# Intra-chunk GLA attention scores: per-chunk diagonal blocks on the tensor engine, and the causal masking that takes them out of PSUM

A Trainium2 kernel in raw Bass, reviewed for correctness before it was run.

## The reference

~~~python
import jax, jax.numpy as jnp
from jax import lax
import numpy as np
D_MODEL = 1024
BATCH = 1
SEQ = 2048
DEPTH = 1
CHUNK = 64
EPS = 1e-6
GLA_HEADS = 4
GLA_DK = 64
GLA_DV = 128
GLA_LOWRANK = 16
GLA_GATE_NORM = 16.0
GLA_QK = GLA_HEADS * GLA_DK
GLA_V = GLA_HEADS * GLA_DV
SWA_HEADS = 8
SWA_KV_HEADS = 2
SWA_HD = 64
SWA_WINDOW = 128
SWA_WIN_CHUNKS = max(1, SWA_WINDOW // CHUNK)
SWA_Q = SWA_HEADS * SWA_HD
SWA_KV = SWA_KV_HEADS * SWA_HD
MIX_WIDTH = GLA_V + SWA_Q
IN_SPLITS = (GLA_QK, GLA_QK, GLA_V, GLA_V, GLA_LOWRANK, SWA_Q, SWA_KV, SWA_KV)
IN_WIDTH = 2 * GLA_QK + 2 * GLA_V + GLA_LOWRANK + SWA_Q + 2 * SWA_KV
N_GROUPS = 4
EXP_PER_GROUP = 8
N_EXPERTS = N_GROUPS * EXP_PER_GROUP
TOP_K = 2
D_FF_EXPERT = 512
MOE_BLOCK = 256
kernel_name = "hymba_gla_swa_sink_hmoe_block"
def rms_norm(x, w):
    xf = x.astype(jnp.float32)
    y = xf * lax.rsqrt(jnp.mean(xf * xf, axis=-1, keepdims=True) + EPS)
    return (y * w.astype(jnp.float32)).astype(x.dtype)
def gla_chunked(q, k, v, log_a):
    B, S, H, dk = q.shape
    nC = S // CHUNK
    f32 = jnp.float32
    def to_chunks(t):
        return t.reshape(B, nC, CHUNK, H, t.shape[-1]).transpose(0, 3, 1, 2, 4).astype(f32)
    qc = to_chunks(q) * (dk ** -0.5)
    kc = to_chunks(k)
    vc = to_chunks(v)
    b = jnp.cumsum(to_chunks(log_a), axis=3)
    b_last = b[:, :, :, -1:]
    q_dec = qc * jnp.exp(b)
    k_inv = kc * jnp.exp(-b)
    k_end = kc * jnp.exp(b_last - b)
    causal = jnp.tril(jnp.ones((CHUNK, CHUNK), dtype=bool))
    att = jnp.einsum('bhnik,bhnjk->bhnij', q_dec, k_inv)
    att = jnp.where(causal, att, 0.0)
    o_intra = jnp.einsum('bhnij,bhnjv->bhniv', att, vc)
    d_state = jnp.einsum('bhnjk,bhnjv->bhnkv', k_end, vc)
    decay = jnp.exp(b_last[:, :, :, 0])
    def step(state, inp):
        dec, ds = inp
        return dec[..., None] * state + ds, state
    s0 = jnp.zeros((B, H, dk, vc.shape[-1]), f32)
    _, s_in = lax.scan(step, s0, (jnp.moveaxis(decay, 2, 0), jnp.moveaxis(d_state, 2, 0)))
    s_in = jnp.moveaxis(s_in, 0, 2)
    o_inter = jnp.einsum('bhnik,bhnkv->bhniv', q_dec, s_in)
    o = o_intra + o_inter
    return o.transpose(0, 2, 3, 1, 4).reshape(B, S, H, vc.shape[-1])
def swa_sink_alibi(q, k, v, sinks):
    B, S, Hq, d = q.shape
    Hkv = k.shape[2]
    R = Hq // Hkv
    nC = S // CHUNK
    W = SWA_WIN_CHUNKS
    qc = q.reshape(B, nC, CHUNK, Hkv, R, d)
    def band(t):
        tc = t.reshape(B, nC, CHUNK, Hkv, d)
        tp = jnp.pad(tc, ((0, 0), (W - 1, 0), (0, 0), (0, 0), (0, 0)))
        return jnp.concatenate([tp[:, w:w + nC] for w in range(W)], axis=2)
    kb = band(k)
    vb = band(v)
    s = jnp.einsum('bnigrd,bnjgd->bngrij', qc, kb, preferred_element_type=jnp.float32) * (d ** -0.5)
    i = jnp.arange(CHUNK)[:, None]
    j = jnp.arange(W * CHUNK)[None, :]
    dist = jnp.abs(i + (W - 1) * CHUNK - j).astype(jnp.float32)
    slopes = (2.0 ** (-8.0 * (jnp.arange(Hq, dtype=jnp.float32) + 1.0) / Hq)).reshape(Hkv, R)
    s = s - slopes[:, :, None, None] * dist
    valid = (jnp.arange(nC)[:, None] - (W - 1) + j // CHUNK) >= 0
    s = jnp.where(valid[None, :, None, None, None, :], s, -jnp.inf)
    sink = jnp.broadcast_to(sinks.astype(jnp.float32).reshape(1, 1, Hkv, R, 1, 1), s.shape[:-1] + (1,))
    p = jax.nn.softmax(jnp.concatenate([s, sink], axis=-1), axis=-1)[..., :-1]
    o = jnp.einsum('bngrij,bnjgd->bnigrd', p.astype(v.dtype), vb)
    return o.reshape(B, S, Hq * d)
def token_mixer(u, w_in, b_in, gla_w_a2, gla_b_a2, gla_norm_w, swa_sinks, w_out):
    B, S, _ = u.shape
    z = u @ w_in + b_in
    points = [int(p) for p in np.cumsum(IN_SPLITS)[:-1]]
    q_a, k_a, v_a, g_a, lr_a, q_b, k_b, v_b = jnp.split(z, points, axis=-1)
    log_a = jax.nn.log_sigmoid((lr_a @ gla_w_a2 + gla_b_a2).astype(jnp.float32)) / GLA_GATE_NORM
    o_a = gla_chunked(q_a.reshape(B, S, GLA_HEADS, GLA_DK), k_a.reshape(B, S, GLA_HEADS, GLA_DK),
                      v_a.reshape(B, S, GLA_HEADS, GLA_DV), log_a.reshape(B, S, GLA_HEADS, GLA_DK))
    o_a = o_a * lax.rsqrt(jnp.mean(o_a * o_a, axis=-1, keepdims=True) + EPS) * gla_norm_w.astype(jnp.float32)
    o_a = (o_a * jax.nn.silu(g_a.reshape(B, S, GLA_HEADS, GLA_DV).astype(jnp.float32)))
    o_a = o_a.reshape(B, S, GLA_V).astype(u.dtype)
    o_b = swa_sink_alibi(q_b.reshape(B, S, SWA_HEADS, SWA_HD), k_b.reshape(B, S, SWA_KV_HEADS, SWA_HD),
                         v_b.reshape(B, S, SWA_KV_HEADS, SWA_HD), swa_sinks).astype(u.dtype)
    return jnp.concatenate([o_a, o_b], axis=-1) @ w_out
def hier_moe(u, w_group, b_group, w_router, b_router, w_gate, w_up, w_down):
    B, S, D = u.shape
    T = B * S
    A = T * TOP_K
    hf = u.reshape(T, D)
    gp = jax.nn.softmax((hf @ w_group).astype(jnp.float32) + b_group.astype(jnp.float32), axis=-1)
    g_w, g_idx = lax.top_k(gp, 1)
    el = ((hf @ w_router).astype(jnp.float32) + b_router.astype(jnp.float32)).reshape(T, N_GROUPS, EXP_PER_GROUP)
    el = jnp.take_along_axis(el, g_idx[:, :, None], axis=1)[:, 0]
    e_val, e_idx = lax.top_k(el, TOP_K)
    gate = jax.nn.softmax(e_val, axis=-1) * g_w
    eid = (g_idx * EXP_PER_GROUP + e_idx).reshape(A)
    order = jnp.argsort(eid)
    eid_s = eid[order]
    tok_s = order // TOP_K
    gate_s = gate.reshape(A)[order]
    sizes = jnp.bincount(eid, length=N_EXPERTS)
    start = jnp.cumsum(sizes) - sizes
    psizes = (sizes + MOE_BLOCK - 1) // MOE_BLOCK * MOE_BLOCK
    pend = jnp.cumsum(psizes)
    pstart = pend - psizes
    dest = pstart[eid_s] + jnp.arange(A) - start[eid_s]
    n_blocks = -(-A // MOE_BLOCK) + N_EXPERTS
    x_pad = jnp.zeros((n_blocks * MOE_BLOCK, D), hf.dtype).at[dest].set(hf[tok_s])
    blk_e = jnp.minimum(jnp.searchsorted(pend, jnp.arange(n_blocks) * MOE_BLOCK, side='right'), N_EXPERTS - 1)
    def expert_block(args):
        xb, e = args
        return (jax.nn.silu(xb @ w_gate[e]) * (xb @ w_up[e])) @ w_down[e]
    y_pad = lax.map(expert_block, (x_pad.reshape(n_blocks, MOE_BLOCK, D), blk_e)).reshape(-1, D)
    y = y_pad[dest] * gate_s[:, None].astype(y_pad.dtype)
    out = jnp.zeros((T, D), y.dtype).at[tok_s].add(y)
    return out.reshape(B, S, D)
def setup_inputs(seed: int = 0) -> dict:
    key = jax.random.key(seed)
    ks = jax.random.split(key, 20)
    f32 = jnp.float32
    L, D = DEPTH, D_MODEL
    nrm = lambda k, shape, s: jax.random.normal(k, shape, f32) * s
    return {
        "x": jax.random.normal(ks[0], (BATCH, SEQ, D), f32),
        "norm1_w": 1.0 + nrm(ks[1], (L, D), 0.02),
        "w_in": nrm(ks[2], (L, D, IN_WIDTH), D ** -0.5),
        "b_in": nrm(ks[3], (L, IN_WIDTH), 0.01),
        "gla_w_a2": nrm(ks[4], (L, GLA_LOWRANK, GLA_QK), GLA_LOWRANK ** -0.5),
        "gla_b_a2": nrm(ks[5], (L, GLA_QK), 0.1),
        "gla_norm_w": 1.0 + nrm(ks[6], (L, GLA_DV), 0.02),
        "swa_sinks": nrm(ks[7], (L, SWA_HEADS), 0.5),
        "w_out": nrm(ks[8], (L, MIX_WIDTH, D), MIX_WIDTH ** -0.5),
        "norm2_w": 1.0 + nrm(ks[9], (L, D), 0.02),
        "w_group": nrm(ks[10], (L, D, N_GROUPS), D ** -0.5),
        "b_group": nrm(ks[11], (L, N_GROUPS), 0.01),
        "w_router": nrm(ks[12], (L, D, N_EXPERTS), D ** -0.5),
        "b_router": nrm(ks[13], (L, N_EXPERTS), 0.01),
        "w_gate": nrm(ks[14], (L, N_EXPERTS, D, D_FF_EXPERT), D ** -0.5),
        "w_up": nrm(ks[15], (L, N_EXPERTS, D, D_FF_EXPERT), D ** -0.5),
        "w_down": nrm(ks[16], (L, N_EXPERTS, D_FF_EXPERT, D), D_FF_EXPERT ** -0.5),
        "final_norm_w": 1.0 + nrm(ks[17], (D,), 0.02),
    }
def reference(x, norm1_w, w_in, b_in, gla_w_a2, gla_b_a2, gla_norm_w, swa_sinks, w_out, norm2_w,
              w_group, b_group, w_router, b_router, w_gate, w_up, w_down, final_norm_w):
    h = x
    for l in range(DEPTH):
        h = h + token_mixer(rms_norm(h, norm1_w[l]), w_in[l], b_in[l], gla_w_a2[l], gla_b_a2[l],
                            gla_norm_w[l], swa_sinks[l], w_out[l])
        h = h + hier_moe(rms_norm(h, norm2_w[l]), w_group[l], b_group[l], w_router[l], b_router[l],
                         w_gate[l], w_up[l], w_down[l])
    return rms_norm(h, final_norm_w)
_drawn_inputs = setup_inputs
def setup_inputs(seed=0):
    import zlib
    import numpy as np
    out = dict(_drawn_inputs(seed))
    spreads = {}
    factors = {'b_in': 2.802,
     'gla_norm_w': 3.571,
     'swa_sinks': 27.568,
     'b_group': 18.276,
     'b_router': 4.728,
     'final_norm_w': 8.285,
     'norm2_w': 3.578}
    for name, (base, spread) in spreads.items():
        noise = np.random.default_rng([zlib.crc32(name.encode()), seed]).standard_normal(out[name].shape)
        drawn = base * np.exp(spread * noise) if base else spread * noise
        out[name] = __import__('jax').numpy.asarray(drawn.astype(out[name].dtype))
    for name, factor in factors.items():
        out[name] = (out[name] * factor).astype(out[name].dtype)
    return out
~~~

## The kernel before

This version passed the check below.

Parts that the change does not touch are left out, as marked.

~~~python
from contextlib import ExitStack
import concourse.bass as bass
import numpy as np
from concourse import mybir
F32 = mybir.dt.float32
BF16 = mybir.dt.bfloat16
I32 = mybir.dt.int32
ALU = mybir.AluOpType
ACT = mybir.ActivationFunctionType
AX = mybir.AxisListType
P = 128
SEQ, D = 2048, 1024
NT = SEQ // P
KD = D // P
CHUNK = 64
EPS = 1e-6
HA, DK, DV, LOWRANK = 4, 64, 128, 16
HB, HD = 8, 64
WK = P + CHUNK
QKA, VA = HA * DK, HA * DV
NEG = -1.0e30
C_QK, C_V, C_G, C_LR, C_QB = 0, 2 * QKA, 2 * QKA + VA, 2 * QKA + 2 * VA, 2 * QKA + 2 * VA + LOWRANK
C_KB = C_QB + HB * HD
C_VB = C_KB + 2 * HD
IN_W = C_VB + 2 * HD
S_QB, S_KB, S_VB, S_LR = C_LR, C_LR + HB * HD, C_LR + HB * HD + 2 * HD, IN_W - LOWRANK
NG, EPG = 4, 8
NE = NG * EPG
NR = NG + NE
FF = 512
KF = FF // P
CAP = 256
MAIN = 160
NOV = 25
NSLOT = (NE + NOV) * CAP
TAIL = 32
SPARE = 2 * P
WIDTHS = (P, P + TAIL // 2, MAIN)
# ... lines 39 to 47 left out
CREDIT = 16
class Semaphores:
    def __init__(self, nc, ctx):
        self.made, self.nc, self.ctx = {}, nc, ctx
    def __call__(self, name):
        if name not in self.made:
            self.made[name] = self.ctx.enter_context(self.nc.semaphore(name))
        return self.made[name]
JOBS = [
    ("qk", 0, {"qk_ready": (1, 1)}), ("qdki", 1, {"qdkiT_ready": (1, 1)}),
    ("u2Ta", 2, {"u2T_ready": (2, 1)}), ("u2Tb", 2, {"u2T_ready": (2, 2)}),
    ("att0", 1, {"att_ready": (2, 1)}), ("att1", 1, {"att_ready": (2, 2)}),
    ("dS0", 1, {"Smid_ready": (1, 1)}),
    ("dS1", 1, {"S_ready": (1, 1)}), ("router", 2, {"logits_ready": (1, 1)}),
    ("v", 0, {"v_ready": (1, 1)}),
    ("pTp", 1, {"pT_ready": (3, 1)}), ("pTc0", 1, {"pT_ready": (3, 2)}),
    ("pTc1", 1, {"pT_ready": (3, 3)}), ("g", 0, {"g_ready": (1, 1)}),
    ("og0", 1, {"og_taken": (2, 1)}), ("og1", 1, {"og_taken": (2, 2)}),
    ("ob0", 1, {"ob_taken": (2, 1)}), ("ob1", 1, {"ob_taken": (2, 2)}),
    ("kv", 0, {"kblr_taken": (1, 1), "vb_ready": (1, 1)}), ("mixAT", 1, {"mixAT_taken": (1, 1)}),
    ("la", 0, {"ls_ready": (1, 1)}), ("qb", 0, {"qbT_ready": (1, 1)}),
    ("xTa", -1, {"uT_ready": (2, 2)}), ("xTb", -1, {"uT_ready": (2, 2)}),
    ("wo0", 1, {"h_ready": (2, 1)}), ("wo1", 1, {"h_ready": (2, 2)}),
    ("s0", 0, {"s_taken": (4, 1)}), ("s1", 0, {"s_taken": (4, 2)}),
    ("s2", 0, {"s_taken": (4, 3)}), ("s3", 0, {"s_taken": (4, 4)}),
    ("bb", 0, {"decays_ready": (1, 1)}), ("bl", 0, {"dec_ready": (1, 1)}),
]
INDEX = {name: k for k, (name, _, _) in enumerate(JOBS)}
def mixer(nc, sem, bank, A, C, scratch, ctx):
    def sb(name, shape, dt=F32):
        return ctx.enter_context(nc.sbuf_tensor(name, shape, dt))
    w_in = sb("w_in_sb", [P, KD, IN_W])
    w_out = sb("w_out_sb", [P, KD, D])
    b_tm = sb("b_tm", [P, C_LR + 2 * HD + LOWRANK])
    b_fm = sb("b_fm", [P, 5])
    norm1 = sb("norm1_sb", [P, KD])
    gnorm = sb("gnorm_sb", [P, DV])
    w_a2 = sb("w_a2_sb", [LOWRANK + 1, QKA])
    sinks = sb("sinks_sb", [P, HB])
    w_r = sb("w_r_sb", [P, KD, NR])
    b_r = sb("b_r_sb", [P, NR])
    alibi = sb("alibi", [P, HB, WK])
    cums = sb("cums", [P, 2, P])
    cind = sb("cind", [P, 2])
    causal = sb("causal", [P, P], I32)
    neghalf = sb("neghalf", [P, HA])
    x = sb("x_sb", [P, D])
    h = sb("h_sb", [P, 2, D])
    xT = sb("xT_in", [P, KD, P])
    ones = sb("ones_row", [P, P])
    diag = sb("rstd_diag", [P, P])
    v2 = sb("v2_sb", [P, D])
    junk = sb("junk", [P, D], BF16)
    uT = sb("uT", [P, KD, P])
    u2T = sb("u2T", [P, KD, P])
    ss = sb("ss", [P, 16])
    qk = sb("qk_sb", [P, 2 * QKA])
    v = sb("v_sb", [P, 2, VA])
    g = sb("g_sb", [P, VA])
    gm = sb("gm", [P, VA])
    lrT = sb("lrT", [LOWRANK + 1, P])
    ls = la_t = sb("la_t", [P, QKA])
    g_t = sb("g_t", [P, VA])
    E = sb("decays", [P, 3, QKA])
    dec = sb("dec", [P, 4])
    qd = sb("qd", [P, QKA])
    ki = sb("ki", [P, QKA])
    ke = sb("ke", [P, QKA])
    qdkiT = sb("qdkiT", [P, 4, P])
    attm = sb("attm", [P, HA, P])
    S = sb("S", [P, 2, 2, DV])
    Smid = sb("Smid", [P, 2, DV])
    mixA = sb("mixA", [P, VA])
    mixT = sb("mixT", [P, KD, P])
    qbT = sb("qbT", [P, 4, P])
    kb = sb("kb_sb", [P, 2, WK])
    vb = sb("vb_sb", [P, 2, 2 * HD + LOWRANK])
    vlo = sb("vlo", [CHUNK, 2 * HD])
    sc = sb("sc", [P, HB, WK])
    pp = g_t[:, :].rearrange("p (h j) -> p h j", h=HB)
# ... lines 128 to 134 left out
    def loads(sp):
# ... lines 136 to 154 left out
        for dst, src in [(sinks[:, :], A["swa_sinks"].to_broadcast([P, HB])),
                         (gnorm[:, :], A["gla_norm_w"].to_broadcast([P, DV])),
                         (cums[:, :, :], A["c_cums"]), (cind[:, :], A["c_cind"]),
                         (causal[:, :], A["c_causal"]),
                         (alibi[:, :, :], A["c_alibi"])]:
            sp.dma_start(dst, src).then_inc(sem("late_consts"), 16)
        sp.dma_start(w_out[:, 0:HA, :], A["w_out"][0, 0:VA, :].rearrange("(k p) n -> p k n", p=P)).then_inc(sem("w_out_loaded"), 16)
        for gg in range(2):
            rows = A["w_out"][0, VA + gg * 4 * HD:VA + (gg + 1) * 4 * HD, :]
            sp.dma_start(w_out[gg * HD:(gg + 1) * HD, HA:KD, :], rows.rearrange("(c p) n -> p c n", p=HD)).then_inc(sem("w_out_loaded"), 16)
        sp.dma_start(w_r[:, :, 0:NG], A["w_group"][0].rearrange("(k p) n -> p k n", p=P)).then_inc(sem("w_out_loaded"), 16)
        sp.dma_start(w_r[:, :, NG:NR], A["w_router"][0].rearrange("(k p) n -> p k n", p=P)).then_inc(sem("w_out_loaded"), 16)
# ... lines 167 to 178 left out
    FIRST, CONSTS, LATE, W_OUT = 5 * 16, 5 * 16, 6 * 16, 7 * 16
# ... lines 180 to 216 left out
    def pe_iter(pe, i, par):
        bk = {name: bank[k % 8] for k, (name, _, _) in enumerate(JOBS)}
        def on(name):
            k = INDEX[name]
            if not runs(k, i):
                return False
            for s, n in bank_free(k, i):
                wait(pe, s, n)
            return True
        def transposes(name, src, n):
            for c in range(n):
                m = pe.transpose(bk[name][:, c * P:(c + 1) * P], src(c), ident)
            m.then_inc(sem(name + "_done"), 1)
        def project(name, lo, hi, col=0, stop_inc=True):
            for k in range(KD):
                m = pe.matmul(bk[name][:, col:col + hi - lo], uT[:, k, :], w_in[:, k, lo:hi],
                              start=k == 0, stop=k == KD - 1)
            return m
        def project_T(name, lo, hi, col):
            for k in range(KD):
                m = pe.matmul(bk[name][0:hi - lo, col:col + P], w_in[:, k, lo:hi], uT[:, k, :],
                              start=k == 0, stop=k == KD - 1)
            return m
        def transpose_x(t):
            wait(pe, sem("diag_ready"), t + 1)
            pe.matmul(bk["xTa"][:, 0:P], ones[:, :], diag[:, :], start=True, stop=True).then_inc(sem("xTa_done"), 1)
        def wo(n, chunks):
            if chunks[0] == HA:
                if not on(f"wo{n}"):
                    return
                if isinstance(i, int) and i == 1 and n == 0:
                    wait(pe, sem("w_out_loaded"), W_OUT)
                wait(pe, sem("ob_taken"), 2 * i)
            elif not runs(INDEX["wo0"], i):
                return
            for k in chunks:
                if k == 0:
                    wait(pe, sem("mixAT_taken"), i)
                m = pe.matmul(bk[f"wo{n}"][:, :], mixT[:, k, :], w_out[:, k, n * 512:(n + 1) * 512],
                              start=k == HA, stop=k == HA - 1)
            if k == HA - 1:
                m.then_inc(sem("wo_done"), 1)
        if isinstance(i, int) and i == 0:
            transpose_x(0)
        if on("qk"):
            if isinstance(i, int) and i == 0:
                wait(pe, sem(f"w_in_loaded{C_QK}"), 16)
            wait(pe, sem("uT_ready"), 2 * i + 2)
            project("qk", C_QK, C_V).then_inc(sem("qk_done"), 1)
        if on("qdki"):
            wait(pe, sem("qdki_ready"), i)
            for c in range(2):
                pe.transpose(bk["qdki"][:, c * P:(c + 1) * P], qd[:, c * P:(c + 1) * P], ident)
            for c in range(2):
                m = pe.transpose(bk["qdki"][:, (2 + c) * P:(3 + c) * P], ki[:, c * P:(c + 1) * P], ident)
            m.then_inc(sem("qdki_done"), 1)
        if on("u2Ta"):
            wait(pe, sem("v2_ready"), i - 1)
            transposes("u2Ta", lambda c: v2[:, c * P:(c + 1) * P], 4)
        if on("u2Tb"):
            transposes("u2Tb", lambda c: v2[:, (4 + c) * P:(5 + c) * P], 4)
        if on("att0") and on("att1"):
            wait(pe, sem("qdkiT_ready"), i)
            for pr in range(2):
                for a in range(2):
                    r = slice(64 * a, 64 * a + 64)
                    m = pe.matmul(bk[f"att{a}"][:, pr * P:(pr + 1) * P], qdkiT[r, 2 + pr, :], qdkiT[r, pr, :],
                                  start=True, stop=True)
                    if pr == 1:
                        m.then_inc(sem("att_done"), 1)
        if runs(INDEX["dS0"], i):
            wait_apart(pe, rider, *bank_free(INDEX["dS0"], i), *bank_free(INDEX["dS1"], i), (sem("ke_ready"), i))
            for hh in range(HA):
                a, pr = hh % 2, hh // 2
                for c in range(2):
                    r = slice(64 * c, 64 * c + 64)
                    m = pe.matmul(bk[f"dS{c}"][64 * a:64 * a + 64, pr * DV:(pr + 1) * DV],
                                  ke[r, hh * DK:(hh + 1) * DK], v[r, 1 - par, hh * DV:(hh + 1) * DV],
                                  start=True, stop=True)
                    if hh == HA - 1:
                        m.then_inc(sem("dS_done"), 1)
        if on("v"):
            if isinstance(i, int) and i == 0:
                wait(pe, sem(f"w_in_loaded{C_V}"), 16)
            project("v", C_V, C_G).then_inc(sem("v_done"), 1)
        if on("router"):
            if isinstance(i, int):
                wait(pe, sem("w_out_loaded"), W_OUT)
            wait(pe, sem("u2T_ready"), 2 * (i - 2) + 2)
            for k in range(KD):
                m = pe.matmul(bk["router"][:, 0:NR], u2T[:, k, :], w_r[:, k, :], start=k == 0, stop=k == KD - 1)
            m.then_inc(sem("router_done"), 1)
        if on("pTp"):
            wait(pe, sem("p_ready"), 2 * i)
            transposes("pTp", lambda c: pp[:, 2 * c:2 * c + 2, :].rearrange("p h j -> p (h j)"), 4)
        for n in range(2):
            if on(f"pTc{n}"):
                transposes(f"pTc{n}", lambda c: sc[:, 4 * n + c, CHUNK:], 4)
        if on("g"):
            if isinstance(i, int) and i == 0:
                wait(pe, sem(f"w_in_loaded{C_G}"), 16)
            project("g", C_G, C_LR).then_inc(sem("g_done"), 1)
        if on("og0") and on("og1"):
            wait(pe, sem("att_ready"), 2 * (i - 1) + 2)
            wait(pe, sem("Smid_ready"), i)
            for hh in range(HA):
                pr, a = hh // 2, hh % 2
                pe.matmul(bk[f"og{a}"][:, pr * DV:(pr + 1) * DV], attm[:, hh, :], v[:, 1 - par, hh * DV:(hh + 1) * DV],
                          start=pr == 0, stop=False, skip_group_check=True)
            for pr in range(2):
                o = slice(pr * DV, (pr + 1) * DV)
                for a in range(2):
                    r = slice(64 * a, 64 * a + 64)
                    pe.matmul(bk[f"og{a}"][0:64, o], qdkiT[r, pr, 0:64], S[r, 1 - par, pr, :],
                              start=False, stop=True, skip_group_check=True)
                    m = pe.matmul(bk[f"og{a}"][64:128, o], qdkiT[r, pr, 64:128], Smid[r, pr, :],
                                  start=False, stop=True, skip_group_check=True)
                    if pr == 1:
                        m.then_inc(sem("og_done"), 1)
        if on("ob0") and on("ob1"):
# ... lines 337 to 339 left out
            for a in range(2):
                for gg in range(2):
                    m = pe.matmul(bk[f"ob{a}"][gg * HD:(gg + 1) * HD, 0:2 * P], vb[:, 1 - par, gg * HD:(gg + 1) * HD],
                                  pTc[:, 4 * gg + a:4 * gg + 4:2, :], start=True, stop=first_tile, skip_group_check=True)
                if first_tile:
                    m.then_inc(sem("ob_done"), 1)
            if not first_tile:
                for a in range(2):
                    r = slice(64 * a, 64 * a + 64)
                    for gg in range(2):
                        vp = vlo[:, gg * HD:(gg + 1) * HD] if a == 0 else vb[64:128, par, gg * HD:(gg + 1) * HD]
                        m = pe.matmul(bk[f"ob{a}"][gg * HD:(gg + 1) * HD, 0:2 * P], vp, pTp[r, 2 * gg:2 * gg + 2, :],
                                      start=False, stop=True, skip_group_check=True)
                    m.then_inc(sem("ob_done"), 1)
        if on("kv"):
# ... lines 355 to 359 left out
        if last:
            wo(0, range(HA, KD))
            wo(1, range(HA, KD))
        if on("mixAT"):
            wait(pe, sem("mixA_ready"), i)
            transposes("mixAT", lambda c: mixA[:, c * P:(c + 1) * P], 4)
        if on("qb"):
            if isinstance(i, int) and i == 0:
                wait(pe, sem("w_qb_loaded"), 16)
            for m_ in range(4):
                m = project_T("qb", S_QB + m_ * P, S_QB + (m_ + 1) * P, m_ * P)
                if m_ == 0:
                    on("la")
                    wait(pe, sem("vb_ready"), i + 1)
                    pe.transpose(bk["la"][0:LOWRANK, QKA:QKA + P], vb[:, par, 2 * HD:], ident).then_inc(sem("lrT_done"), 1)
                if m_ == 2:
                    wait(pe, sem("lrT_ready"), i + 1)
                    pe.matmul(bk["la"][:, 0:QKA], lrT[:, :], w_a2[:, :], start=True, stop=True).then_inc(sem("la_done"), 1)
            m.then_inc(sem("qb_done"), 1)
        if (not isinstance(i, int) or i + 1 < NT) and on("xTa"):
            transpose_x(i + 1)
        for n in range(2):
            wo(n, range(HA) if last else (*range(HA, KD), *range(HA)))
        for gg in range(2):
            if on(f"s{2 * gg}") and on(f"s{2 * gg + 1}"):
                wait(pe, sem("qbT_ready"), i + 1)
                wait(pe, sem("kb_ready"), i + 1)
                for m_ in range(2):
                    for a in range(2):
                        r = slice(64 * a, 64 * a + 64)
                        m = pe.matmul(bk[f"s{2 * gg + a}"][:, m_ * WK:(m_ + 1) * WK], qbT[r, 2 * gg + m_, :], kb[r, gg, :],
                                      start=True, stop=True)
                        if m_ == 1:
                            m.then_inc(sem("s_done"), 1)
        if on("bb"):
# ... lines 395 to 397 left out
            for n in range(2):
                m = pe.matmul(bk["bb"][:, n * QKA:(n + 1) * QKA], cums[:, n, :], ls[:, :], start=True, stop=True)
            m.then_inc(sem("bb_done"), 1)
        if on("bl"):
# ... lines 402 to 405 left out
    BK = {name: bank[k % 8] for k, (name, _, _) in enumerate(JOBS)}
    def act_iter(act, i, par):
# ... lines 408 to 415 left out
        if old:
# ... lines 417 to 420 left out
            for n, (name, dst) in enumerate((("pTp", pTp[:, :, :]), ("pTc0", pTc[:, 0:4, :]), ("pTc1", pTc[:, 4:8, :]))):
                wait(act, sem(name + "_done"), i)
                wait(act, sem("ob_done"), 2 * (i - 1))
                act.activation(dst.rearrange("p a b -> p (a b)"), BK[name][:, :], ACT.Copy).then_inc(sem("pT_ready"), 1)
        if not isinstance(i, int) or i + 1 < NT:
            wait(act, sem("rstd1_ready"), i + 1)
# ... lines 427 to 442 left out
        if new:
# ... lines 444 to 448 left out
            act.activation(kb[0:64, 0, CHUNK:], BK["kv"][0:64, 0:P], ACT.Identity, bias=b_fm[0:64, 4:5])\
                .then_inc(sem("kb_halves"), 1)
            act.activation(kb[64:128, 1, CHUNK:], BK["kv"][64:128, 0:P], ACT.Identity, bias=b_fm[64:128, 4:5])\
                .then_inc(sem("kblr_taken"), 1)
        if old:
            wait(act, sem("mixAT_done"), i)
            act.activation(mixT[:, 0:4, :].rearrange("p a b -> p (a b)"), BK["mixAT"][:, :], ACT.Copy)\
                .then_inc(sem("mixAT_taken"), 1)
        if new:
            wait(act, sem("lrT_done"), i + 1)
            wait(act, sem("la_done"), i)
            act.activation(lrT[0:LOWRANK, :], BK["la"][0:LOWRANK, QKA:QKA + P], ACT.Copy).then_inc(sem("lrT_ready"), 1)
            wait(act, sem("la_done"), i + 1)
            wait(act, sem("bl_done"), i)
            act.activation(la_t[:, :], BK["la"][:, 0:QKA], ACT.Abs).then_inc(sem("la_abs"), 1)
            act.wait_ge(sem("la_abs"), 2 * i + 1)
            act.activation(la_t[:, :], la_t[:, :], ACT.Exp, scale=-1.0).then_inc(sem("la_abs"), 1)
# ... lines 466 to 468 left out
            for n in range(4):
                m = act.activation(qbT[:, n, :], BK["qb"][:, n * P:(n + 1) * P], ACT.Identity, bias=b_fm[:, n:n + 1])
            m.then_inc(sem("qbT_ready"), 1)
            wait(act, sem("g_ready"), i + 1)
# ... lines 473 to 482 left out
        if new:
# ... lines 484 to 486 left out
            wait(act, sem("ke_ready"), i)
            act.activation(E[:, 0:2, :].rearrange("p a b -> p (a b)"), BK["bb"][:, :], ACT.Exp)
            act.activation(E[:, 2, :], BK["bb"][:, 0:QKA], ACT.Exp, scale=-1.0).then_inc(sem("decays_ready"), 1)
            wait(act, sem("bl_done"), i + 1)
            wait(act, sem("S_ready"), i)
            act.activation(dec[:, :], BK["bl"][:, 0:4], ACT.Exp).then_inc(sem("dec_ready"), 1)
            wait(act, sem("nm_ready"), i + 1)
            for hh in range(HB):
                act.activation(sc[:, hh, :], sc[:, hh, :], ACT.Exp, bias=nm[:, hh:hh + 1], accum_out=sums[:, hh:hh + 1])
            act.activation(esink, esink, ACT.Exp).then_inc(sem("exps_ready"), 1)
    def dve_iter(v_, i, par):
# ... lines 498 to 506 left out
        def spread_x(t):
# ... lines 508 to 510 left out
            for k in range(KD):
                m = dve.scalar_tensor_tensor(uT[:, k, :], xT[:, k, :], norm1[:, k:k + 1], BK["xTa"][:, 0:P], ALU.mult, ALU.mult)
                if k % 4 == 3:
                    m.then_inc(sem("uT_ready"), 1)
        if isinstance(i, int) and i == 0:
            dve.memset(ones[:, :], 1.0)
            dve.memset(nought[:, :], 0.0).then_inc(sem("filled"), 1)
            dve.memset(lrT[:, :], 1.0).then_inc(sem("filled"), 1)
            dve.memset(attm[:, :, :], 0.0).then_inc(sem("filled"), 1)
            dve.memset(S[:, 0, :, :], 0.0).then_inc(sem("filled"), 1)
            dve.memset(kb[:, :, 0:CHUNK], 0.0).then_inc(sem("filled"), 1)
            wait(v_, sem("first_consts"), FIRST)
            normalise_x(0)
            spread_x(0)
        if old:
# ... lines 526 to 528 left out
            dve.scalar_tensor_tensor(qd[:, :], qk[:, 0:QKA], DK ** -0.5, E[:, 0, :], ALU.mult, ALU.mult)
            dve.tensor_tensor(ki[:, :], qk[:, QKA:], E[:, 2, :], ALU.mult).then_inc(sem("qdki_ready"), 1)
            dve.tensor_tensor(ke[:, :], qk[:, QKA:], E[:, 1, :], ALU.mult).then_inc(sem("ke_ready"), 1)
            wait(v_, sem("exps_ready"), i)
            dve.tensor_tensor(den, sums, esink, ALU.add).then_inc(sem("den_steps"), 1)
            v_.wait_ge(sem("den_steps"), 2 * (i - 1) + 1)
            dve.reciprocal(rden, den).then_inc(sem("den_steps"), 1)
            v_.wait_ge(sem("den_steps"), 2 * (i - 1) + 2)
            wait(v_, sem("gm_ready"), i)
            for dst, lo, hi in ((pp[:, :, :], 0, CHUNK), (sc[:, :, CHUNK:], CHUNK, WK)):
                dve.tensor_tensor(dst, sc[:, :, lo:hi], rden.unsqueeze(2).to_broadcast([P, HB, hi - lo]), ALU.mult)\
                    .then_inc(sem("p_ready"), 1)
        if new:
            if isinstance(i, int) and i == 0:
                wait(v_, sem("b_qk_loaded"), 16)
            if not isinstance(i, int) or i >= 1:
                wait(v_, sem("s_done"), 4 * i)
                dve.tensor_copy(kb[:, :, 0:CHUNK], kb[:, :, P:WK])
            wait(v_, sem("qk_done"), i + 1)
            dve.tensor_tensor(qk[:, :], BK["qk"][:, :], b_tm[:, C_QK:C_V], ALU.add).then_inc(sem("qk_ready"), 1)
        if old2:
            for n, name in enumerate(("u2Ta", "u2Tb")):
                wait(v_, sem(name + "_done"), i - 1)
                wait(v_, sem("router_done"), i - 2)
                dve.tensor_tensor(u2T[:, 4 * n:4 * n + 4, :], BK[name][:, :].rearrange("p (a b) -> p a b", a=4),
                                  norm2[:, 4 * n:4 * n + 4].unsqueeze(2).to_broadcast([P, 4, P]), ALU.mult)\
                    .then_inc(sem("u2T_ready"), 1)
        if old:
            for a in range(2):
                if isinstance(i, int) and i == 1:
                    wait(v_, sem("filled"), 5)
                wait_apart(v_, rider, (sem("og_done"), 2 * (i - 1)),
                           (sem("att_done"), 2 * (i - 1) + a + 1))
                dve.copy_predicated(attm[:, a::2, :], causal[:, None, :].to_broadcast([P, 2, P]),
                                    BK[f"att{a}"][:, 0:2 * P].rearrange("p (a b) -> p a b", a=2))\
                    .then_inc(sem("att_ready"), 1)
        if old:
            wait(v_, sem("dS_done"), 2 * (i - 1) + 2)
            wait(v_, sem("dec_ready"), i)
            for pr in range(2):
                m = dve.scalar_tensor_tensor(Smid[:, pr, :], S[:, 1 - par, pr, :], dec[:, 2 * pr:2 * pr + 1],
                                             BK["dS0"][:, pr * DV:(pr + 1) * DV], ALU.mult, ALU.add)
            m.then_inc(sem("Smid_ready"), 1)
            v_.wait_ge(sem("Smid_ready"), i)
            for pr in range(2):
                m = dve.scalar_tensor_tensor(S[:, par, pr, :], Smid[:, pr, :], dec[:, 2 * pr + 1:2 * pr + 2],
                                             BK["dS1"][:, pr * DV:(pr + 1) * DV], ALU.mult, ALU.add)
            m.then_inc(sem("S_ready"), 1)
        if new:
            wait(v_, sem("v_done"), i + 1)
            if isinstance(i, int) and i == 0:
                wait(v_, sem("consts"), CONSTS)
            dve.tensor_tensor(v[:, par, :], BK["v"][:, :], b_tm[:, C_V:C_G], ALU.add).then_inc(sem("v_ready"), 1)
            if not isinstance(i, int) or i + 1 < NT:
                normalise_x(i + 1)
        if old2:
            wait(v_, sem("router_done"), i - 1)
            t = i - 2
            dst = logits[:, t, :] if isinstance(t, int) else logits[:, bass.ds(t, 1), :].rearrange("p o n -> p (o n)")
            dve.tensor_tensor(dst, BK["router"][:, 0:NR], b_r[:, :], ALU.add).then_inc(sem("logits_ready"), 1)
        if new:
            wait(v_, sem("g_done"), i + 1)
            wait(v_, sem("gm_ready"), i)
            dve.tensor_tensor(g[:, :], BK["g"][:, :], b_tm[:, C_G:C_LR], ALU.add).then_inc(sem("g_ready"), 1)
        if old:
            wait(v_, sem("rstdg_ready"), i)
            wait(v_, sem("mixAT_done"), i - 1)
            wait(v_, sem("gm_ready"), i)
            for a in range(2):
                dve.tensor_tensor(mixA[:, :].rearrange("p (a c b) -> p a c b", a=2, c=2)[:, :, a, :],
                                  BK[f"og{a}"][:, 0:2 * DV].rearrange("p (a b) -> p a b", a=2),
                                  ss[:, 12 + a:16:2].unsqueeze(2).to_broadcast([P, 2, DV]), ALU.mult)\
                    .then_inc(sem("og_taken"), 1)
            v_.wait_ge(sem("og_taken"), 2 * i)
            dve.tensor_tensor(mixA[:, :], mixA[:, :], gm[:, :], ALU.mult).then_inc(sem("mixA_ready"), 1)
        if new:
            wait(v_, sem("kblr_taken"), i + 1)
            wait(v_, sem("ob_done"), 2 * i)
            dve.tensor_tensor(vb[:, par, :], BK["kv"][:, P:2 * P + LOWRANK], b_tm_vb, ALU.add).then_inc(sem("vb_ready"), 1)
            if not isinstance(i, int) or i >= 1:
                dve.tensor_copy(vlo[:, :], vb[64:128, 1 - par, 0:2 * HD]).then_inc(sem("vlo_ready"), 1)
            wait(v_, sem("kb_halves"), i + 1)
            dve.tensor_copy(kb[64:128, 0, CHUNK:], kb[0:64, 0, CHUNK:])
            dve.tensor_copy(kb[0:64, 1, CHUNK:], kb[64:128, 1, CHUNK:]).then_inc(sem("kb_ready"), 1)
            wait(v_, sem("la_ln"), i + 1)
            dve.scalar_tensor_tensor(ls[:, :], BK["la"][:, 0:QKA], 0.0, la_t[:, :], ALU.min, ALU.subtract)\
                .then_inc(sem("ls_ready"), 1)
            if not isinstance(i, int) or i + 1 < NT:
                spread_x(i + 1)
        if old:
            wait(v_, sem("xr_loaded"), 16 * i)
            for n in range(2):
                wait(v_, sem("wo_done"), 2 * (i - 1) + n + 1)
                hs = h[:, 1 - par, n * 512:(n + 1) * 512]
                dve.tensor_tensor(hs, BK[f"wo{n}"][:, :], hs, ALU.add).then_inc(sem("h_ready"), 1)
        if new:
            wait(v_, sem("g_ln"), i + 1)
# ... lines 626 to 629 left out
            for n in range(4):
                wait(v_, sem("s_done"), 4 * i + n + 1)
                heads = slice(4 * (n // 2) + n % 2, 4 * (n // 2) + 4, 2)
                dve.scalar_tensor_tensor(sc[:, heads, :], BK[f"s{n}"][:, 0:2 * WK].rearrange("p (a b) -> p a b", a=2),
                                         HD ** -0.5, alibi[:, heads, :], ALU.mult, ALU.add).then_inc(sem("s_taken"), 1)
            v_.wait_ge(sem("s_taken"), 4 * i + 4)
            if isinstance(i, int) and i == 0:
                dve.memset(sc[:, :, 0:CHUNK], NEG).then_inc(sem("filled"), 1)
                v_.wait_ge(sem("filled"), 6)
            dve.tensor_reduce(m_, sc[:, :, :], AX.X, ALU.max).then_inc(sem("max_steps"), 1)
# ... lines 640 to 649 left out
    def pool_iter(po, i, par):
# ... lines 651 to 665 left out
        if old:
            rstd("ssg_ready", "rstdg_ready", "meang", 2 * i, i, ss[:, 4:8], ss[:, 12:16], HA, DV,
                 (sem("mixA_ready"), i - 1))
            rstd("ss2_ready", "rstd2_ready", "mean2", i, i, ss[:, 8:9], ss[:, 9:10], 1, D,
                 (sem("v2_ready"), i - 1))
        if new:
            if isinstance(i, int) and i == 0:
                wait(po, sem("late_consts"), LATE)
            wait(po, sem("mixA_ready"), i)
            wait(po, sem("sig_ready"), i + 1)
            pool.tensor_tensor(gm[:, :], g[:, :], g_t[:, :], ALU.mult).then_inc(sem("gm_step"), 1)
            po.wait_ge(sem("gm_step"), i + 1)
            pool.tensor_tensor(gm[:, :].rearrange("p (a b) -> p a b", a=HA), gm[:, :].rearrange("p (a b) -> p a b", a=HA),
                               gnorm[:, None, :].to_broadcast([P, HA, DV]), ALU.mult).then_inc(sem("gm_ready"), 1)
    return loads, act_loads, sp_iter, pe_iter, act_iter, dve_iter, pool_iter
def pipeline(eng, step):
    step(eng, 0, 0)
    step(eng, 1, 1)
    with eng.Fori(1, NT // 2) as pair:
        step(eng, 2 * pair, 0)
        step(eng, 2 * pair + 1, 1)
    step(eng, NT, 0)
    step(eng, NT + 1, 1)
def host_constants():
    i, j = np.arange(P)[None, :], np.arange(P)[:, None]
    same = (i // CHUNK) == (j // CHUNK)
    q, k = np.arange(P)[:, None], np.arange(P + CHUNK)[None, :]
    kpos = k - CHUNK
    back = q // CHUNK - np.floor_divide(kpos, CHUNK)
    slopes = 2.0 ** (-8.0 * (np.arange(HB) + 1.0) / HB)
    alibi = np.where((back >= 0) & (back <= 1), -slopes[:, None, None] * np.abs(q - kpos)[None], NEG)
    return {
        "c_ident": np.eye(P, dtype=np.float32),
        "c_cums": np.stack([((j <= i) & same) / 16.0, ((j > i) & same) / 16.0], 1).astype(np.float32),
        "c_cind": (np.arange(P)[:, None] // CHUNK == np.arange(2)[None, :]).astype(np.float32) / 16.0,
        "c_causal": ((j <= i) & same).astype(np.int32),
        "c_alibi": np.ascontiguousarray(alibi.transpose(1, 0, 2)).astype(np.float32),
        "c_neghalf": np.full((P, HA), -0.5, np.float32),
        "c_rank": (j < i).astype(np.float32) - 1.0,
        "c_tie": np.tile(np.arange(EPG, 0, -1, dtype=np.float32), (P, 1)),
        "c_cols": np.tile(np.arange(NE, dtype=np.float32) * CAP, (P, 1)),
        "c_ovj": np.arange(NOV, dtype=np.float32)[None, :],
        "c_tok": (1 + np.arange(NT)[None, :] * P + np.arange(P)[:, None]).astype(np.float32),
        "c_rep": np.concatenate([np.tile(np.eye(P, TAIL, dtype=np.float32), (1, P // TAIL)),
                                 np.arange(P, dtype=np.float32)[:, None] // TAIL,
                                 (SEQ + 1 + np.arange(2) * P + np.arange(P)[:, None])], 1).astype(np.float32),
        "c_iota": np.tile(np.arange(P, dtype=np.float32), (P, 1)),
    }
def routing(nc, sem, bank, A, K, scratch, ctx):
    def sb(name, shape, dt=F32):
        return ctx.enter_context(nc.sbuf_tensor(name, shape, dt))
    rank_c = sb("rank_c", [P, P])
    ones = sb("ones", [P, P])
    cols = sb("cols", [P, NE])
    ovj = sb("ovj", [1, NOV])
    tok = sb("tok", [P, NT])
    iota = sb("iota", [P, P])
    rep = sb("rep", [P, P + 3])
    NCOL = NSLOT // P
    column_t = sb("column_t", [P, 2 * NT, NCOL])
    idx_f = sb("idx_f", [P, NE])
    empty = sb("empty", [P, NCOL])
    put_f = sb("put_f", [P, NCOL])
    spread = sb("spread", [P, 2, NE])
    place = sb("place", [P, 2 * NT, P])
    column = sb("column", [P, 2 * NT, NCOL])
    lof, hif = sb("slot_lo_f", [P, 2 * NT]), sb("slot_hi_f", [P, 2 * NT])
    gmax, wsum, gw = sb("gmax", [P, NT]), sb("wsum", [P, NT]), sb("gw", [P, NT])
    eg, ohg, pg = sb("eg", [P, NT, NG]), sb("ohg", [P, NT, NG]), sb("pg", [P, NT, NG])
# ... lines 735 to 738 left out
    OH = sb("OH", [P, 2, NT, NE])
    OHs, OHcum = sb("OHs", [P, NE, NT]), sb("OHcum", [P, NE, NT])
    later = sb("later", [P, NE, NT])
    tot, cnt, nov, cumov, base = (sb(n, [P, NE]) for n in ("tot", "cnt", "nov", "cumov", "base"))
    novi = sb("novi", [P, NE], I32)
    one_row = sb("one_row", [P, NE])
    slot = sb("slot", [P, 2, NT])
    lo, hi = (sb(n, [P, 2, NT], I32) for n in ("slot_lo", "slot_hi"))
    ovc, meta_f = sb("ovc", [1, NOV, NE]), sb("meta_f", [1, NE + NOV + 1])
    logits, gates, dest, idx, meta = K["logits"], K["gates"], K["dest"], K["idx"], K["meta"]
# ... lines 749 to 763 left out
    def pe_part(pe):
        pe.wait_ge(sem("onehots_ready"), 1)
        pe.wait_ge(sem("route_consts"), 6 * 16)
        pe.matmul(bank[0][:, :], rank_c[:, :], flat(OHs), start=True, stop=False)
        pe.matmul(bank[0][:, :], ones[:, :], flat(OHcum), start=False, stop=True)
        pe.matmul(bank[1][:, 0:NE], ones[:, :], tot[:, :], start=True, stop=True).then_inc(sem("ranks_done"), 1)
        for g in range(2 * NT):
            if g % PART == 0:
# ... lines 772 to 774 left out
        pe.wait_ge(sem("spread_args"), 1)
        pe.matmul(bank[3][:, 0:NE], rep[:, 0:P], idx_f[:, :], start=True, stop=True).then_inc(sem("slot_sums"), 1)
        for g in range(2 * NT):
            if g % PART == 0:
# ... lines 779 to 781 left out
        pe.wait_ge(sem("spread_args"), 2)
        pe.matmul(bank[7][:, 0:2 * NE], rep[:, 0:P], spread[:, :, :].rearrange("p a b -> p (a b)"), start=True, stop=True)\
            .then_inc(sem("slot_sums"), 1)
    PART = 8
# ... lines 786 to 911 left out
def experts(nc, sem, bank, A, K, scratch, W, ctx):
    def sb(name, shape, dt=F32):
        return ctx.enter_context(nc.sbuf_tensor(name, shape, dt))
# ... lines 915 to 924 left out
    G, U, XB, YB = bank[0:2], bank[2:4], bank[4:6], bank[6:8]
# ... lines 926 to 1112 left out
def finish(nc, sem, A, scratch, W, ctx):
    def sb(name, shape, dt=F32):
        return ctx.enter_context(nc.sbuf_tensor(name, shape, dt))
    PIECES = ((0, 1), (1, 4), (4, 12), (12, 16))
# ... lines 1117 to 1154 left out
def program(nc, A):
    with ExitStack() as ctx:
        sem = Semaphores(nc, ctx)
        bank = [ctx.enter_context(nc.psum_tensor(f"bank{n}", [P, 512], F32)) for n in range(8)]
        def sb(name, shape, dt=F32):
            return ctx.enter_context(nc.sbuf_tensor(name, shape, dt))
# ... lines 1161 to 1165 left out
        K = {"put": put, "weight": weight, "ident": ident[:, :], "norm2": norm2[:, :], "logits": logits, "tie": tie, "gates": gates, "dest": dest[:, :],
             "idx": idx[:, :], "meta": meta}
        scratch = {"h": nc.dram_tensor("h_dram", (SEQ + SPARE, D), F32).ap(), "v2": nc.dram_tensor("v2_dram", (SEQ, D), F32).ap()}
        with ExitStack() as mem:
            mix_sp_loads, mix_act_loads, mix_sp, mix_pe, mix_act, mix_dve, mix_pool = mixer(nc, sem, bank, A, K, scratch, mem)
        wts = ctx.enter_context(nc.sbuf_tensor("wts", [P, 3 * KD * FF], F32))
# ... lines 1172 to 1307 left out
def kernel(**inputs):
# ... lines 1309 to 1320 left out
    A = {k: nc.dram_tensor(k + "_in", v.shape, mybir.dt.from_np(v.dtype), kind="ExternalInput").ap() for k, v in a.items()}
    A["out"] = nc.dram_tensor("out", (SEQ, D), F32, kind="ExternalOutput").ap()
# ... lines 1323 to 1326 left out
~~~

## The change

The causal score matrix of each 128-token tile is nonzero only in its two 64×64 diagonal blocks, so the change computes just those blocks for each head. The matmuls become 64×64 tiles placed by head half (rows) and chunk (columns). Bank `att0` holds chunk 0 of all four heads and `att1` holds chunk 1. The mask shrinks to one 64-column triangle, and each predicated copy writes one chunk's diagonal block of `attm`, whose off-diagonal blocks stay at the zeros of the first memset.

~~~diff
--- before.py
+++ after.py
@@ -88,9 +88,9 @@
     b_r = sb("b_r_sb", [P, NR])
     alibi = sb("alibi", [P, HB, WK])
     cums = sb("cums", [P, 2, P])
     cind = sb("cind", [P, 2])
-    causal = sb("causal", [P, P], I32)
+    causal = sb("causal", [P, CHUNK], I32)
     neghalf = sb("neghalf", [P, HA])
     x = sb("x_sb", [P, D])
     h = sb("h_sb", [P, 2, D])
     xT = sb("xT_in", [P, KD, P])
@@ -278,13 +278,15 @@
         if on("att0") and on("att1"):
             wait(pe, sem("qdkiT_ready"), i)
             for pr in range(2):
                 for a in range(2):
-                    r = slice(64 * a, 64 * a + 64)
-                    m = pe.matmul(bk[f"att{a}"][:, pr * P:(pr + 1) * P], qdkiT[r, 2 + pr, :], qdkiT[r, pr, :],
-                                  start=True, stop=True)
-                    if pr == 1:
-                        m.then_inc(sem("att_done"), 1)
+                    r, hh = slice(64 * a, 64 * a + 64), 2 * pr + a
+                    for c in range(2):
+                        t = slice(CHUNK * c, CHUNK * c + CHUNK)
+                        m = pe.matmul(bk[f"att{c}"][t, hh * CHUNK:(hh + 1) * CHUNK], qdkiT[r, 2 + pr, t], qdkiT[r, pr, t],
+                                      start=True, stop=True)
+                        if hh == HA - 1:
+                            m.then_inc(sem("att_done"), 1)
         if runs(INDEX["dS0"], i):
             wait_apart(pe, rider, *bank_free(INDEX["dS0"], i), *bank_free(INDEX["dS1"], i), (sem("ke_ready"), i))
             for hh in range(HA):
                 a, pr = hh % 2, hh // 2
@@ -558,10 +560,11 @@
                 if isinstance(i, int) and i == 1:
                     wait(v_, sem("filled"), 5)
                 wait_apart(v_, rider, (sem("og_done"), 2 * (i - 1)),
                            (sem("att_done"), 2 * (i - 1) + a + 1))
-                dve.copy_predicated(attm[:, a::2, :], causal[:, None, :].to_broadcast([P, 2, P]),
-                                    BK[f"att{a}"][:, 0:2 * P].rearrange("p (a b) -> p a b", a=2))\
+                t = slice(CHUNK * a, CHUNK * a + CHUNK)
+                dve.copy_predicated(attm[t, :, t], causal[t, None, :].to_broadcast([CHUNK, HA, CHUNK]),
+                                    BK[f"att{a}"][t, 0:HA * CHUNK].rearrange("p (a b) -> p a b", a=HA))\
                     .then_inc(sem("att_ready"), 1)
         if old:
             wait(v_, sem("dS_done"), 2 * (i - 1) + 2)
             wait(v_, sem("dec_ready"), i)
@@ -697,9 +700,9 @@
     return {
         "c_ident": np.eye(P, dtype=np.float32),
         "c_cums": np.stack([((j <= i) & same) / 16.0, ((j > i) & same) / 16.0], 1).astype(np.float32),
         "c_cind": (np.arange(P)[:, None] // CHUNK == np.arange(2)[None, :]).astype(np.float32) / 16.0,
-        "c_causal": ((j <= i) & same).astype(np.int32),
+        "c_causal": (np.arange(P)[:, None] % CHUNK <= np.arange(CHUNK)[None, :]).astype(np.int32),
         "c_alibi": np.ascontiguousarray(alibi.transpose(1, 0, 2)).astype(np.float32),
         "c_neghalf": np.full((P, HA), -0.5, np.float32),
         "c_rank": (j < i).astype(np.float32) - 1.0,
         "c_tie": np.tile(np.arange(EPG, 0, -1, dtype=np.float32), (P, 1)),
~~~

## The check

The check is the build for the chip, then a run in the instruction-level simulator with its race detector on. The run must end, and the outputs must be finite and agree with the reference within bounds. The ways it can end:

A. it passes
B. a data race: two accesses to the same memory (SBUF, PSUM or DRAM) that nothing orders, a PSUM bank conflict among them
C. a semaphore race: a wait that different increments can meet, or an increment or clear that is not ordered with a wait and can change what the wait sees
D. deadlock or hang: instructions wait on each other for ever, whether the build finds the cycle, the simulator stops, or the run times out
E. NaN or inf turns up in an output or on the way
F. wrong values: finite, but they differ from the reference by more than the check allows
G. a read of memory that was never written or still holds another tile's data, or an access out of bounds
H. the build refuses the kernel: no space, an operand or instruction that the hardware rules do not allow, or a check of the builder such as low-precision accumulation
I. the chip stops the program with an error

## The review, before the run

**Values and indices.** `bk[f"att{c}"][t, hh * CHUNK:(hh + 1) * CHUNK]` receives keys of chunk c on partitions and queries of chunk c on columns. `hh = 2 * pr + a` agrees with `attm[:, hh, :]` in the `og` matmuls. Four heads fill columns 0:256, which is exactly the `0:HA * CHUNK` that is read. The new mask `p % 64 <= i` equals the old `(j <= i) & same` inside each diagonal block. The off-diagonal blocks are never written after `dve.memset(attm[:, :, :], 0.0)`, and `filled` 5 orders that memset before the first copy. Safe.

**Shapes and operands.** `attm[t, :, t]`, the broadcast mask and the PSUM view are all [64, 4, 64] and start at partition 64a. The mask is still 4 bytes wide. The DMA source is `c_causal`, now [128, 64], matching the tile. The tile is 256 bytes per partition smaller, so space is no issue. Later mixer buffers move down by 256 bytes; only an overlay that relied on exact placement could notice. Safe as far as shown.

**Semaphores.** `att_done` still rises twice per trip, now at hh=3 with c=0 and then c=1. The copy for a=0 waits for 2(i-1)+1, when bank `att0` is complete. The copy for a=1 waits for 2(i-1)+2. Matmuls complete in program order, so the increment on the last one covers the earlier heads. `att_ready` still rises twice. The jobs after att0 and att1 in banks 4 and 5 are `pTc1` (index 12) and `g` (13), and the copy order still matches the releases `(2, 1)` and `(2, 2)`. `og_done` still protects `attm` from the previous trip's readers. No count changed, so neither a hang nor a semaphore race is visible.

**Written bits.** Every score matmul has `start=True, stop=True` and its own columns. A later start clears bits of the bank's quadrants but not data, and nothing accumulates. Safe.

**Row tiles against banks.** This is the place that deserves the least trust. The operands `qdkiT[r, ...]` start at partition 64a, so a picks the row tile. The output partitions start at 64c, so c picks the column tile. Before, the bank was `att{a}`: one row tile, one bank. Now it is `att{c}`, and the issue order is:

- (row 0, col 0) → bank 4, partitions 0–63
- (row 0, col 64) → bank 5, partitions 64–127
- (row 64, col 0) → bank 4, partitions 0–63
- (row 64, col 64) → bank 5, partitions 64–127

The first and third use disjoint parts of the array, so they can run together, yet both write bank 4 in quadrants 0 and 1. The second and fourth do the same in bank 5, quadrants 2 and 3. The columns differ (0:64 against 64:128), but that does not help.

The Trainium skill's PSUM page says different row tiles may not access the same bank at once, and that software must keep them apart. It reports a collision when two row tiles of one tiling mode write one bank × quadrant with four or more fp32 columns. Here each matmul writes 64. No semaphore or wait stands between the two matmuls.

The rest of the kernel keeps this rule. `dS{c}` takes `ke[r, ...]` with r chosen by c. `s{2 * gg + a}`, the row-tiled part of `ob{a}`, and the state matmuls of `og{a}` each put row tile a in its own bank. The old scores would have fitted one bank at 4 × 128 columns, yet they were spread over two banks by a. The new loop resembles the `dS` loop, but there c is the row tile, and here it is the column tile.

The remaining doubt is whether the simulator treats two matmuls of the same engine as concurrent. If it takes tensor-engine writes as strictly serial, the arithmetic is right and the version passes.

Chances: A 0.40, B 0.49, C 0.01, D 0.01, E 0.01, F 0.02, G 0.02, H 0.02, I 0.02.

Forecast: B

## The result

The version failed with a data race.

~~~text
PsumBankConflict: PSUM bank conflict (core 0): PE WRITE(bank4) and the earlier PE WRITE(bank4) both use PSUM bank 4, partitions 0-31, and nothing orders them: the earlier instruction is PE instruction #101 and engine PE is only synchronized with PE instructions through #100. PSUM collision: two Tensor Engine matmuls from different row tiles (stationary operands at SBUF partitions 0 and 64, tiling mode 64x64) write the same PSUM bank quadrant (partitions 0-63 and 0-63) without ordering. The PE array runs different row tiles of one tiling mode concurrently; on trn2 this is NRT error 1004 (PSUM_COLLISION) at 4 or more fp32 columns per matmul and silently wrong sums at 1-2 columns. Order the two with a semaphore wait, or put them on different banks. (neuron-cc's scheduler fences such pairs, in a pass concourse does not run; Tile serializes the accesses to each PSUM bank.)
Prior Instruction I-489 :  PE Matmult wait:S[qdkiT_ready]>=1 out=[dt.float32@bank4_set:[[512, 64], [1, 64]]] in=[dt.float32@qdkiT_set:[[512, 64], [1, 64]], dt.float32@qdkiT_set+256:[[512, 64], [1, 64]]] start_tensor_calc=True stop_tensor_calc=True tile_size=(64, 64) tile_position=(0, 0) 
Current Instruction I-491 :  PE Matmult out=[dt.float32@bank4_set+64:[[512, 64], [1, 64]]] in=[dt.float32@qdkiT_set+32768:[[512, 64], [1, 64]], dt.float32@qdkiT_set+33024:[[512, 64], [1, 64]]] start_tensor_calc=True stop_tensor_calc=True tile_size=(64, 64) tile_position=(64, 0) 
~~~

## The repair

A later version passed the same check. Against the failing version:

~~~diff
--- before.py
+++ after.py
@@ -269,29 +269,29 @@
                 pe.transpose(bk["qdki"][:, c * P:(c + 1) * P], qd[:, c * P:(c + 1) * P], ident)
             for c in range(2):
                 m = pe.transpose(bk["qdki"][:, (2 + c) * P:(3 + c) * P], ki[:, c * P:(c + 1) * P], ident)
             m.then_inc(sem("qdki_done"), 1)
         if on("u2Ta"):
             wait(pe, sem("v2_ready"), i - 1)
             transposes("u2Ta", lambda c: v2[:, c * P:(c + 1) * P], 4)
         if on("u2Tb"):
             transposes("u2Tb", lambda c: v2[:, (4 + c) * P:(5 + c) * P], 4)
-        if on("att0") and on("att1"):
-            wait(pe, sem("qdkiT_ready"), i)
+        if runs(INDEX["att0"], i):
+            wait_apart(pe, rider, *bank_free(INDEX["att0"], i), *bank_free(INDEX["att1"], i), (sem("qdkiT_ready"), i))
             for pr in range(2):
                 for a in range(2):
-                    r, hh = slice(64 * a, 64 * a + 64), 2 * pr + a
+                    r = slice(64 * a, 64 * a + 64)
                     for c in range(2):
                         t = slice(CHUNK * c, CHUNK * c + CHUNK)
-                        m = pe.matmul(bk[f"att{c}"][t, hh * CHUNK:(hh + 1) * CHUNK], qdkiT[r, 2 + pr, t], qdkiT[r, pr, t],
+                        m = pe.matmul(bk[f"att{a}"][t, pr * CHUNK:(pr + 1) * CHUNK], qdkiT[r, 2 + pr, t], qdkiT[r, pr, t],
                                       start=True, stop=True)
-                        if hh == HA - 1:
-                            m.then_inc(sem("att_done"), 1)
+                    if pr == 1:
+                        m.then_inc(sem("att_done"), 1)
         if runs(INDEX["dS0"], i):
             wait_apart(pe, rider, *bank_free(INDEX["dS0"], i), *bank_free(INDEX["dS1"], i), (sem("ke_ready"), i))
             for hh in range(HA):
                 a, pr = hh % 2, hh // 2
                 for c in range(2):
                     r = slice(64 * c, 64 * c + 64)
                     m = pe.matmul(bk[f"dS{c}"][64 * a:64 * a + 64, pr * DV:(pr + 1) * DV],
                                   ke[r, hh * DK:(hh + 1) * DK], v[r, 1 - par, hh * DV:(hh + 1) * DV],
                                   start=True, stop=True)
@@ -555,22 +555,22 @@
                 dve.tensor_tensor(u2T[:, 4 * n:4 * n + 4, :], BK[name][:, :].rearrange("p (a b) -> p a b", a=4),
                                   norm2[:, 4 * n:4 * n + 4].unsqueeze(2).to_broadcast([P, 4, P]), ALU.mult)\
                     .then_inc(sem("u2T_ready"), 1)
         if old:
             for a in range(2):
                 if isinstance(i, int) and i == 1:
                     wait(v_, sem("filled"), 5)
                 wait_apart(v_, rider, (sem("og_done"), 2 * (i - 1)),
                            (sem("att_done"), 2 * (i - 1) + a + 1))
-                t = slice(CHUNK * a, CHUNK * a + CHUNK)
-                dve.copy_predicated(attm[t, :, t], causal[t, None, :].to_broadcast([CHUNK, HA, CHUNK]),
-                                    BK[f"att{a}"][t, 0:HA * CHUNK].rearrange("p (a b) -> p a b", a=HA))\
-                    .then_inc(sem("att_ready"), 1)
+                for t in (slice(0, CHUNK), slice(CHUNK, P)):
+                    m = dve.copy_predicated(attm[t, a::2, t], causal[t, None, :].to_broadcast([CHUNK, 2, CHUNK]),
+                                            BK[f"att{a}"][t, 0:2 * CHUNK].rearrange("p (a b) -> p a b", a=2))
+                m.then_inc(sem("att_ready"), 1)
         if old:
             wait(v_, sem("dS_done"), 2 * (i - 1) + 2)
             wait(v_, sem("dec_ready"), i)
             for pr in range(2):
                 m = dve.scalar_tensor_tensor(Smid[:, pr, :], S[:, 1 - par, pr, :], dec[:, 2 * pr:2 * pr + 1],
                                              BK["dS0"][:, pr * DV:(pr + 1) * DV], ALU.mult, ALU.add)
             m.then_inc(sem("Smid_ready"), 1)
             v_.wait_ge(sem("Smid_ready"), i)
             for pr in range(2):
~~~

## Which parts matter

Each of these was run through the same check:

- only the part of the repair at lines 278 to 288 (from `if on("att0") and on("att1"):`) of the failing version: gave wrong values ("output 0 (1, 2048, 1024): relative error 1.340e+00 (under 2e-2 is asked for); farthest at (0, 625, 293): 23.39649200439453 for -32.16812515258789")
- only the part of the repair at lines 564 to 567 (from `t = slice(CHUNK * a, CHUNK * a + CHUNK)`) of the failing version: failed with a data race, as before

## Why

**The fault.** The output bank of each score matmul is chosen by chunk `c`, while its row tile is chosen by head half `a`. The line is `m = pe.matmul(bk[f"att{c}"][t, hh * CHUNK:(hh + 1) * CHUNK], qdkiT[r, 2 + pr, t], qdkiT[r, pr, t],`. Here `r = slice(64 * a, 64 * a + 64)` sets the operand partitions and so the row tile. `t` sets the output partitions and so the column tile.

**How the message comes about.** `att0` has index 4 in `JOBS`, so it lies in bank 4. For `pr` = 0 the loop issues these in order:

- a=0, c=0: row tile 0, bank 4, partitions 0–63, columns 0:64
- a=0, c=1: row tile 0, bank 5, partitions 64–127
- a=1, c=0: row tile 64, bank 4, partitions 0–63, columns 64:128

The tool names the first and third. I-489 writes `bank4_set` at `tile_position=(0, 0)`. I-491 writes `bank4_set+64` at `tile_position=(64, 0)`. Its operand offset 32768 is 64 rows of 512 elements, so it starts at partition 64, which is a=1.

Program order on one engine does not settle the pair, because different row tiles of one tiling mode run concurrently. No wait stands between them: the tool says PE is synchronized only through #100, and the earlier matmul is #101. Disjoint columns do not help, since the conflict goes by bank and quadrant. The a=1, c=1 matmul stands in the same relation to the a=0, c=1 matmul in bank 5. No report for it was shown.

The wait on I-489, `S[qdkiT_ready]>=1`, is the value that `wait(pe, sem("qdkiT_ready"), i)` asks for at i = 1. The fault does not depend on the trip.

**What removes it.** The repair writes to `bk[f"att{a}"][t, pr * CHUNK:(pr + 1) * CHUNK]`. The score matmuls of each bank then come from one row tile only. The two column tiles `c` still share a bank, but on partitions 0–63 and 64–127, which are different quadrants. The work that may overlap no longer shares a bank and quadrant, so this is a cure and does not merely silence the check.

**What the other lines do.** Bank `att{a}` now holds heads a and a+2 with both chunks, so the copy must follow. The repair reads 2 × 64 columns for each chunk and writes `attm[t, a::2, t]`.

The runs of parts agree. With the vector-engine part alone the race stays. With the tensor-engine part alone the race is gone and the values are wrong. In that mix the old copy reads `0:HA * CHUNK`, four head slots, from a bank whose score matmuls now fill only columns 0:128. For a=0 it puts head 2's block into head 1's place and takes heads 2 and 3 from columns that no score matmul wrote. In the order of the code, the job that last wrote those columns is `s2` of the trip before in bank 4 (`s3` in bank 5), at `2 * WK` = 384 columns.

**Not settled.** The tensor-engine part also replaces `if on("att0") and on("att1"):` by `runs` and `wait_apart`. No run separates this from the bank change. Those waits stand before the loops and cannot order two matmuls inside them, so they should have nothing to do with the cure (not run). Why they were changed is not shown.

## On a chip

It would do harm. The Trainium skill's PSUM page reports that two matmuls from different row tiles of one tiling mode writing one bank × quadrant raise a collision, error 1004, at four or more fp32 columns, and each matmul here writes 64. This version itself was not run on a chip.

## The review in hindsight

The review named the cause and the right letter. The deciding step was to list row tile, column tile, bank and partitions for the four matmuls in issue order, and to see that "the first and third use disjoint parts of the array, so they can run together, yet both write bank 4 in quadrants 0 and 1". Those are the two instructions the tool reported.

It supported this with the rest of the kernel: `dS{c}`, `s{2 * gg + a}` and the state matmuls of `og{a}` each give a row tile its own bank. It also noticed that the old scores were spread over two banks though they would have fitted in one.

Clearing the values, the semaphore counts and the written bits was consistent with the repair, which keeps the mask, the two `att_done` increments and the two `att_ready` increments per trip. The chance of 0.40 left on a pass came from an open question about the checker, stated as such, and not from an error in reading the code.

## What to carry to other kernels

When a matmul is cut into tiles smaller than the array, write down for each piece the start partition of its operands (row tile), the start partition of its output (column tile) and its bank. Two pieces with different row tiles of one tiling mode must not write the same bank and quadrant unless a semaphore wait that covers the first one's completion, or an explicit drain, stands between them; program order and disjoint columns are not enough. Different column tiles of one row tile can share a bank without this collision, because they write different 32-partition quadrants. If the bank assignment changes, the reader of the bank must change with it: here the tensor-engine half alone gave wrong values.
